# A change to a kernel

A Trainium2 kernel in raw Bass. Each change is traced through the code before it is run; then its result is given, and at the end why.

## The inputs

From the reference program:

~~~python
D_MODEL = 1024
BATCH = 1
SEQ = 512
DEPTH = 1
A_HEADS = 16
A_HEAD_DIM = 64
A_WIDTH = A_HEADS * A_HEAD_DIM
DILATED_PATTERNS = ((128, 1), (512, 4), (2048, 16))
N_BUCKETS = 32
MAX_EXACT = N_BUCKETS // 2
MAX_DISTANCE = 2048
M_HEADS = 4
M_WIDTH = 2 * D_MODEL
M_HEAD_DIM = M_WIDTH // M_HEADS
CONV_K = 4
QKV_BLOCK = 4
CHUNK = 64
EPS = 1e-6
N_IN = 4 * A_WIDTH + 3 * M_WIDTH + 2 * D_MODEL
SPLIT_POINTS = (A_WIDTH, 2 * A_WIDTH, 3 * A_WIDTH, 4 * A_WIDTH, 4 * A_WIDTH + M_WIDTH, 4 * A_WIDTH + 2 * M_WIDTH, 4 * A_WIDTH + 3 * M_WIDTH)
_first_inputs = first_inputs
_narrow_inputs = first_inputs
DEPTH_2 = 2
CTX_LEN = 256
GRID_W = 64
N_EVEN = (DEPTH_2 + 1) // 2
N_ODD = DEPTH_2 // 2
RET_HEADS = 4
RET_HEAD_DIM = D_MODEL // 8
RET_W = RET_HEADS * RET_HEAD_DIM
RET_CHUNK = 128
ROPE_BASE = 10000.0
ROPE_PAIRS = (RET_HEAD_DIM // 8, 3 * RET_HEAD_DIM // 16, 3 * RET_HEAD_DIM // 16)
CONV_CH = D_MODEL // 2
CONV_K_2 = 31
EVEN_IN = 4 * RET_W + 2 * CONV_CH
def setup_inputs(seed=0):
    out = dict(first_inputs(seed))
    for name, value in second_inputs(seed + 1).items():
        if name != "x":
            out[name + "_2"] = value
    return out
def setup_inputs(seed=0):
    import zlib
    import numpy as np
    out = dict(_drawn_inputs(seed))
    spreads = {}
    factors = {'conv_ln_w_2': 4.791, 'conv_ln_b_2': 4.601, 'c_ctx_2': 2.884}
    for name, (base, spread) in spreads.items():
        noise = np.random.default_rng([zlib.crc32(name.encode()), seed]).standard_normal(out[name].shape)
        drawn = base * np.exp(spread * noise) if base else spread * noise
        out[name] = jnp.asarray(drawn.astype(out[name].dtype))
    for name, factor in factors.items():
        out[name] = (out[name] * factor).astype(out[name].dtype)
    return out
~~~

## The kernel

This version passes the check below. Parts that the changes do not touch are left out, as marked.

~~~python
import math
from contextlib import ExitStack
import concourse.bass as bass
import numpy as np
from concourse import mybir
P = 128
S = 512
CTX = 256
D = 1024
KT = D // P
EPS = 1e-6
HB = (4, 5, 7, 6)
ROPE_PAIRS = (16, 24, 24)
TOEP = 2 * S - P
# ... lines 15 to 17 left out
SB, SO = (2, 2, 1, 0), (256, 0, 0, 0)
FF = 22
CW = S + 30
PW = S + 16
# ... lines 22 to 52 left out
        self.engine, self.sem, self.n = engine, sem, 0
# ... lines 54 to 63 left out
def body(nc, ctx, xt, ctxt, cols, blocks, bd_qk, bd_v, fold_w, fold_c, c_rows, rel, ada, pool_w, sg_w, sg_rows, square, hot,
# ... lines 65 to 68 left out
    def sem(name):
        if name not in sems:
            sems[name] = ctx.enter_context(nc.semaphore(name))
        return sems[name]
    raw = sb("raw", [P, 2, 2048])
    w_hi = sb("w_hi", [P, 2, 2048], F32R)
    w_lo = sb("w_lo", [P, 2, 2048], F32R)
    x_hi = sb("x_hi", [P, KT, S], F32R)
    x_lo = sb("x_lo", [P, KT, S], F32R)
# ... lines 78 to 82 left out
    coef = sb("coef", [P, 5, 8])
    ones = sb("ones", [P, P])
    sq = sb("sq", [P, 2, S])
    tt = sb("tt", [P, 2, S])
    vr = sb("vr", [P, 2, S])
    var, root = vr[:, 0, :], vr[:, 1, :]
    low = sb("low", [P, KT * S])
    def c1(name, j):
        return col[:, COL[name] + j:COL[name] + j + 1]
# ... lines 92 to 143 left out
    skew = nc.dram_tensor("skew", (16, S + P), F32, kind="Internal").ap()
    e1 = ExitStack()
    conv_c = sb("conv_c", [P, 4, S], stack=e1)
    conv_u = sb("conv_u", [P, 4, CW], stack=e1)
    q_r = sb("q_r", [P, 4, S], stack=e1)
    k_r = sb("k_r", [P, 4, S], stack=e1)
    v_r = sb("v_r", [P, 4, S], stack=e1)
    g_r = sb("g_r", [P, 4, S], stack=e1)
    k_x = sb("k_x", [P, 4, CTX], stack=e1)
    v_x = sb("v_x", [P, 2, S], stack=e1)
    rope_t = sb("rope_t", [P, 2, S], stack=e1)
    rope_u = sb("rope_u", [P, 2, CTX], stack=e1)
    diff_t = sb("diff_t", [P, TOEP], stack=e1)
    ahead = sb("ahead", [P, TOEP], stack=e1)
    behind = sb("behind", [P, TOEP], stack=e1)
    lg = sb("lg", [P, 48], stack=e1)
    e2 = ExitStack()
    c_hi = sb("c_hi", [P, KT, CTX], F32R, stack=e2)
    c_lo = sb("c_lo", [P, KT, CTX], F32R, stack=e2)
    e2.close()
    e2 = ExitStack()
    w_r = sb("w_r", [P, 6, S], stack=e2)
    decay = sb("decay", [P, TOEP], stack=e2)
# ... lines 167 to 172 stand in the diff
    hid_lo = sb("hid_lo", [P, FF, S], F32R, stack=f1)
    f1.close()
    o1 = ExitStack()
    pc = sb("pc", [P, 4, PW], stack=o1)
# ... lines 177 to 202 left out
    bank = [ctx.enter_context(nc.psum_tensor(f"bank{i}", [P, S], F32)) for i in range(8)]
    raw_in = [sem("raw_in0"), sem("raw_in1")]
    hi_done, lo_done, mm_done = sem("hi_done"), sem("lo_done"), sem("mm_done")
    ev_act, ev_dve = sem("ev_act"), sem("ev_dve")
    LEAD = 4
    evs = {"act": 0, "dve": 0}
    EV = {}
# ... lines 210 to 217 left out
        EV[name] = (by, dict(evs))
# ... lines 219 to 221 left out
    def upto(point):
        order = ["x_m", "mlstm", "att", "first", "ada", "even", "ffn0", "odd", "end"]
        return order.index(point) <= order.index(stop)
# ... lines 225 to 228 left out
    def _(sp):
        def stream(lo, hi):
            with sp.Fori((lo - 2) // 2, (hi - 2) // 2) as i:
                for s in range(2):
                    sp.wait_ge(lo_done, 2 * i + s + 1)
                    sp.dma_start(raw[:, s, :], blocks[ds(2 * i + s + 2, 1)].rearrange("a p n -> p (a n)"))\
                      .then_inc(raw_in[s], 16)
        for s in range(2):
            sp.dma_start(raw[:, s, :], blocks[s]).then_inc(raw_in[s], 16)
# ... lines 238 to 240 left out
        with sp.Fori(0, ADA // 2) as i:
            for s in range(2):
                n = 2 * i + s
                sp.wait_ge(lo_done, n + (a0 - 1))
                sp.dma_start(raw[:, s, :], blocks[ds(n + a0, 1)].rearrange("a p n -> p (a n)")).then_inc(raw_in[s], 16)
                for r in range(3):
                    sp.wait_ge(sem(f"ada_sum{r}"), n + 1)
                    sp.dma_start(ada_w[:, r, :], ada[ds(3 * n + r, 1)].rearrange("a p d -> p (a d)"))\
# ... lines 249 to 255 stand in the diff
          .then_inc(sem("out_sent"), 16)
        sp.wait_ge(sem("out_sent"), 16)
    @block.gpsimd
    def _(pool):
        with pool.Fori(0, blocks_here // 2) as i:
            for s in range(2):
                pool.wait_ge(hi_done, 2 * i + s + 1)
                pool.tensor_tensor(w_lo[:, s, :], raw[:, s, :], w_hi[:, s, :].bitcast(F32), ALU.subtract)\
                    .then_inc(lo_done, 1)
    @block.scalar
    def _(act):
        own = Tally(act, sem("act_own"))
        def split(n, s, after):
            act.wait_ge(raw_in[s], 16 * n + 16)
            act.wait_ge(mm_done, after)
            act.activation(w_hi[:, s, :], raw[:, s, :], ACT.Copy).then_inc(hi_done, 1)
        def stage(name, free, between=None):
            n0, g0, per = FIRST[name], GROUP0[name], PER[name]
            blocks_ = COUNT[name]
            def pair(i, last=False):
                for s in range(2):
                    if not (last and s == 1):
                        split(n0 // 2 + i + (s + 1) // 2, 1 - s, 1 + g0 + per * (2 * i + s))
                    if free:
                        for m in range(per):
                            act.wait_ge(mm_done, 2 + g0 + per * (2 * i + s) + m)
                            free(per * (2 * i + s) + m, (per * s + m) % 4, i)
                if between:
                    between(i)
            pairs = blocks_ // 2
            whole = pairs - 1 if name == LAST else pairs
            if whole > 1:
                with act.Fori(0, whole) as i:
                    pair(i)
            elif whole == 1:
                pair(0)
            if name == LAST:
                pair(whole, last=True)
        act.sem_inc(ev_act, LEAD)
        act.sem_inc(sem("xc_ready"), 4)
        for k in range(0, KT, 4):
            act.dma_start(pb[:, k:k + 4, :], xt[:, k:k + 4, :]).then_inc(sem(f"x_in{k}"), 16)
        act.dma_start(col[:, :], cols).then_inc(sem("consts"), 16)
        act.dma_start(sq_c[:, :, :], square[:, 0:2, :]).then_inc(sem("consts"), 16)
        act.dma_start(neg, square[:, 2, :]).then_inc(sem("consts"), 16)
        act.dma_start(fold[:, :, :, :], fold_w).then_inc(sem("fold_in"), 16)
# ... lines 302 to 325 stand in the diff
                    act.activation(dst[:, k, :n], tt[:, k % 2, :n], ACT.Copy).then_inc(sem("xh_ready"), 1)
# ... lines 327 to 337 stand in the diff
            act.activation(conv_in[:, b, 3:3 + S], bank[b][:, :], ACT.Copy).then_inc(ev_act, 1)
        def x_m_silu(i):
            for b in range(4):
                act.wait_ge(sem("conv_done"), 4 + 4 * i + b + 1)
                act.activation(x_c[:, ds(4 * i + b, 1), :], conv_out[:, b, :], ACT.Silu).then_inc(sem("xc_ready"), 1)
        act.wait_ge(sem("pad_ready"), 1)
        stage("x_m", x_m_free, x_m_silu)
        if not upto("mlstm"):
# ... lines 346 to 348 left out
        def query_key(h):
            for j in range(8):
                act.wait_ge(sem("qk_mm"), 8 * h + j + 1)
                dst = (q_t, k_t)[j // 4][:, j % 4, :]
# ... lines 353 to 360 left out
        own(act.activation(gb, ga, ACT.Exp, scale=-1.0))
        act.activation(ga, gb, ACT.Ln, bias=1.0).then_inc(sem("ln_ready"), 1)
        act.wait_ge(sem("bm_ready"), 1)
        act.activation(rows[32:36, :], root[32:36, :], ACT.Exp, scale=-1.0).then_inc(sem("rows_ready"), 1)
# ... lines 365 to 401 left out
                act.dma_start(c_x, c_rows[:, 0, :]).then_inc(sem("c_in"), 16)
                act.dma_start(c_ctx, c_rows[:, 1, :]).then_inc(sem("c_in"), 16)
# ... lines 404 to 406 left out
        act.wait_ge(sem("c_in"), 32)
# ... lines 408 to 414 left out
        def load_strip(h):
            src = bass.AP(skew.tensor, h * (S + P), [[1, P], [1, S]])
# ... lines 417 to 422 left out
        stage("k_a", lambda g, b, i: act.activation(k_a[:, ds(g, 1), :], bank[b][:, :], ACT.Copy).then_inc(ev_act, 1))
        stage("v_a", None)
        def pc_half(h):
# ... lines 426 to 428 left out
            act.activation(p_c[:, 0:S], bank[4][:, :], ACT.Copy).then_inc(sem("pc_act"), 1)
        for h in range(16):
# ... lines 431 to 434 left out
            for i in range(4):
                o = TRI_AT[i]
                last = act.activation(p_r[:, o:o + P * (i + 1)], s_r[:, o:o + P * (i + 1)], ACT.Exp,
                                      bias=stat(h, 1)[:, i:i + 1], accum_out=stat(h, 2)[:, i:i + 1])
# ... lines 439 to 445 left out
        stage("z_a", lambda g, b, i: act.activation(z_a[:, ds(g, 1), :], bank[b][:, :], ACT.Silu).then_inc(ev_act, 1))
        for c in range(8):
            act.wait_ge(sem("yz_f"), c + 1)
            act.activation(yz_hi[:, c, :], tt[:, c % 2, :], ACT.Copy).then_inc(sem("yz_h"), 1)
        act.wait_ge(sem("yz_l"), 8)
        act.dma_start(res, xt).then_inc(sem("res_in"), 16)
        def gate_b(g, more=0):
            return col[:, ds(g + (COL["gate_b"] + more), 1)]
        stage("gate_a", lambda g, b, i: act.activation(gate[:, ds(g, 1), :], bank[b][:, :], ACT.Sigmoid, bias=gate_b(g)).then_inc(ev_act, 1))
        stage("w_pa", None)
        act.wait_ge(ev_dve, LEAD + EV["gate_m"][1]["dve"])
        def merged_hi(i):
            for b in range(4):
                act.wait_ge(sem("mrg"), 4 * i + b + 1)
# ... lines 460 to 472 stand in the diff
        if not upto("even"):
# ... lines 474 to 483 stand in the diff
            if b >= 2:
                act.wait_ge(sem("u_made"), b - 1)
            act.activation(sq[:, b % 2, :], bank[b][:, :], ACT.Sigmoid).then_inc(ev_act, 1)
        stage("b_e", b_free)
        def swapped(scale):
            def free(src, to, other):
                act.activation(to, src, ACT.Copy, scale=scale)
                act.activation(other[0:64], src[64:P], ACT.Copy, scale=scale)
# ... lines 492 to 494 left out
        stage("q_r", lambda g, b, i: q_swap(bank[b][:, :], q_r[:, g, :], g_r[:, g, :]).then_inc(ev_act, 1))
        k_swap = swapped(1.0)
        def k_free(g, b, i):
            h = g // 2
            if g % 2 == 0:
                k_swap(bank[b][:, :], k_r[:, h, :], v_r[:, h, :]).then_inc(ev_act, 1)
            else:
                swap = v_x[:, :, :].rearrange("p a (b n) -> p (a b) n", n=CTX)[:, h, :]
                k_swap(bank[b][:, :CTX], k_x[:, h, :], swap).then_inc(ev_act, 1)
        stage("k_r", k_free)
        def v_free(g, b, i):
            if g == 0:
                act.wait_ge(sem("roped"), 12)
            s, t = g // 6, g % 6
            dst = v_r[:, t, 256 * s:256 * s + 256] if t < 4 else v_x[:, t - 4, 256 * s:256 * s + 256]
            act.activation(dst, bank[b][:, 0:256], ACT.Copy).then_inc(ev_act, 1)
        stage("v_r", v_free)
        own(act.activation(lg[:, 8:16], col[:, COL["decay"]:COL["decay"] + 8], ACT.Abs))
# ... lines 513 to 550 stand in the diff
        def ffn(i):
            norm(lambda k: res[:, k, :], shift=shift(48 * i + 24), after=("even_out", "odd_out")[i])
            before = EV[f"up{i}"][1]["dve"]
            n0, g0 = FIRST[f"up{i}"], GROUP0[f"up{i}"]
            with act.Fori(0, FF // 2) as j:
                for s in range(2):
# ... lines 557 to 559 left out
                    act.wait_ge(ev_dve, LEAD + before + n - 1)
                    act.activation(sq[:, s, :], bank[2 * s][:, :], ACT.Silu).then_inc(ev_act, 1)
                    act.wait_ge(ev_dve, LEAD + before + n + 1)
                    act.activation(hid_hi[:, ds(n, 1), :], tt[:, s, :], ACT.Copy).then_inc(sem("hid_h"), 1)
# ... lines 564 to 574 left out
        stage("pool", lambda g, b, i: act.activation(pc[:, g, 8:8 + S], bank[b][:, :], ACT.Copy).then_inc(ev_act, 1))
        stage("u_s", lambda g, b, i: act.activation(u_s[:, g, :], bank[b][:, :], ACT.Gelu).then_inc(ev_act, 1))
        stage("v_s", lambda g, b, i: act.activation(v_s[:, b, 256 * (g // 4):256 * (g // 4) + 256], bank[b][:, 0:256], ACT.Gelu)
              .then_inc(ev_act, 1))
        for g in range(4):
            act.wait_ge(sem("pool_mm"), g + 1)
            act.activation(x_hi[:, g, :], bank[4 + g % 2][:, :], ACT.Copy, scale=c1("pool_scale", g)).then_inc(sem("omix_hi"), 1)
        act.wait_ge(sem("sg_var"), 1)
        act.activation(bn[:, :, 8:9], bn[:, :, 7:8], ACT.Sqrt).then_inc(sem("sg_root"), 1)
        for g in range(4):
            act.wait_ge(sem("omix_f"), g + 1)
            act.activation(x_hi[:, 4 + g, :], tt[:, g % 2, :], ACT.Copy).then_inc(sem("omix_hi"), 1)
        stage("odd_out", None)
# ... lines 588 to 594 stand in the diff
        norms = [0, 0]
        def ada_sums(name, i, s):
            n, early = 2 * i + (ADA_AT[name] + s), ADA_AT[name] < 8
            dve.wait_ge(sem("ada_kept"), n + 1)
            for r in range(2 if early else 0):
                dve.wait_ge(sem(f"ada_in{r}"), 16 * n + 16)
                dve.wait_ge(sem("ada_ctx"), 2 * n + r + 1)
                dve.tensor_tensor_reduce(spare, ada_w[:, r, :], c_ctx, 1.0, 0.0, ALU.mult, ALU.add,
# ... lines 603 to 618 left out
        def stage(name, free):
            g0, per = GROUP0[name], PER[name]
            blocks_ = COUNT[name]
            def pair(i):
                for s in range(2):
                    if name in ADA_AT:
                        ada_sums(name, i, s)
                    if free:
                        for m in range(per):
                            dve.wait_ge(mm_done, 2 + g0 + per * (2 * i + s) + m)
                            free(per * (2 * i + s) + m, (per * s + m) % 4, i)
            if blocks_ > 2:
                n0 = own.n
                with dve.Fori(0, blocks_ // 2) as i:
                    pair(i)
# ... lines 634 to 647 stand in the diff
                    dve.scalar_tensor_tensor(tt[:, k % 2, :n], src(k), scale(k), root[:, :n], ALU.mult, ALU.mult)\
                       .then_inc(sem("t_ready"), 1)
                if k and into is None:
                    dve.wait_ge(sem("xh_ready"), 8 * w + k)
                    if shift is None:
                        dve.tensor_tensor(dst[1][:, k - 1, :n], tt[:, (k - 1) % 2, :n], dst[0][:, k - 1, :n].bitcast(F32), ALU.subtract)\
                           .then_inc(sem("xl_ready"), 1)
                    else:
# ... lines 656 to 664 stand in the diff
        dve.memset(ones[:, :], 1.0).then_inc(sem("ones_ready"), 1)
        dve.wait_ge(sem("consts"), 48)
        norm(lambda k: pb[:, k, :], lambda k: c1("g_in", k))
# ... lines 668 to 680 left out
        def values_out(i, b):
            g = 4 * i + b
            dve.wait_ge(sem("vg_mm"), 4 + g + 1)
            for half in range(2):
                src = bank[4 + 2 * (b % 2) + half]
                part = src[:, 0:272].rearrange("p (t n) -> p t n", n=136)
                dst = v_m[:, 2 * half:2 * half + 2, ds(g * P, P)]
                dve.tensor_copy(dst, part[:, :, 0:P])
                acc = g_tok[:, 2 * half:2 * half + 2, :]
                step = dve.tensor_tensor(acc, acc, part[:, :, P:136], ALU.add)
# ... lines 691 to 693 left out
            dve.sem_inc(sem("vg_done"), 1)
        n0 = own.n
        with dve.Fori(0, 4) as i:
            own.n = n0 + 20 * i
            for b in range(5):
# ... lines 699 to 703 left out
                dve.wait_ge(ev_act, LEAD + g + 1)
# ... lines 705 to 707 left out
                for tap in range(1, 4):
                    step = dve.scalar_tensor_tensor(y, conv_in[:, b, tap:tap + S], cw(g, tap), y, ALU.mult, ALU.add)
# ... lines 710 to 712 left out
        own.n = n0 + 20 * 4
        if not upto("mlstm"):
            dve.sem_inc(sem("out_ready"), 1)
# ... lines 716 to 782 left out
            dve.sem_inc(sem("out_ready"), 1)
# ... lines 784 to 808 left out
        for h in range(16):
# ... lines 810 to 813 left out
            for i in range(4):
                o, n = TRI_AT[i], P * (i + 1)
                src = bank[SB[i]][:, SO[i]:SO[i] + n]
# ... lines 817 to 827 left out
        if not upto("first"):
            dve.sem_inc(sem("out_ready"), 1)
            return
        stage("z_a", None)
        for c in range(9):
            if c < 8:
                dve.wait_ge(ev_act, LEAD + EV["gate_a"][1]["act"])
# ... lines 835 to 846 left out
        dve.wait_ge(ev_dve, LEAD + EV["gate_m"][1]["dve"])
        n0 = own.n
        with dve.Fori(0, 2) as i:
            own.n = n0 + 4 * i
            for b in range(4):
# ... lines 852 to 854 left out
                dve.wait_ge(ev_act, LEAD + EV["gate_m"][1]["act"] + g + 1)
                own(dve.tensor_tensor(tt[:, b % 2, :], gate[:, ds(g, 1), :], pb[:, ds(g, 1), :], ALU.mult))
                dve.tensor_tensor(merged[:, ds(g, 1), :], merged[:, ds(g, 1), :], tt[:, b % 2, :], ALU.add).then_inc(sem("mrg"), 1)
            for b in range(4):
                g = 4 * i + b
                dve.wait_ge(sem("mrg_hi"), g + 1)
                dve.tensor_tensor(yz_lo[:, ds(g, 1), :], merged[:, ds(g, 1), :], yz_hi[:, ds(g, 1), :].bitcast(F32), ALU.subtract)\
                   .then_inc(sem("mrg_lo"), 1)
        own.n = n0 + 8
        dve.wait_ge(sem("res_in"), 16)
# ... lines 865 to 875 stand in the diff
        own(dve.tensor_tensor(mod_c[:, :], mod_c[:, :], col[:, b0:b0 + 16], ALU.add))
        for j, (m0, w0, who) in enumerate(((8, 0, 0), (32, 8, 0), (56, 16, 0), (80, 24, 0), (8, 0, 1))):
            w0 += COL["norm_w"]
# ... lines 879 to 893 stand in the diff
            last = dve.tensor_tensor(conv_u[:, b, 15:15 + S], conv_u[:, b, 15:15 + S], sq[:, b % 2, :], ALU.mult)
            last.then_inc(sem("u_made"), 1)
        def convolve(c0):
            w = COL["conv2_w"]
            dve.wait_ge(sem("u_made"), c0 + 2)
            for c in (c0, c0 + 1):
                last = dve.tensor_scalar(conv_c[:, c, :], conv_u[:, c, 0:S], col[:, w + 31 * c:w + 31 * c + 1], None, ALU.mult)
# ... lines 901 to 910 left out
            dve.sem_inc(sem("conv_made"), 2)
        def rope(x, other, table):
            own(dve.tensor_tensor(x, x, table[:, 0, :], ALU.mult))
            own(dve.tensor_tensor(other, other, table[:, 1, :], ALU.mult))
            dve.tensor_tensor(x, x, other, ALU.add).then_inc(sem("roped"), 1)
        convolve(0)
        dve.wait_ge(sem("rope_in"), 32)
        for h in range(4):
            dve.wait_ge(ev_act, LEAD + EV["q_r"][1]["act"] + h + 1)
            rope(q_r[:, h, :], g_r[:, h, :], rope_t)
        for h in range(4):
            dve.wait_ge(ev_act, LEAD + EV["k_r"][1]["act"] + 2 * h + 2)
# ... lines 923 to 927 left out
        own(dve.tensor_scalar(lg[:, 0:8], col[:, COL["decay"]:COL["decay"] + 8], 0.0, None, ALU.min))
        own(dve.tensor_tensor(lg[:, 0:8], lg[:, 0:8], lg[:, 8:16], ALU.subtract))
        for j in range(2):
            dve.tensor_scalar(lg[:, 24 + 4 * j:28 + 4 * j], lg[:, 0:4], float(CTX - P * j), None, ALU.mult)
            dve.tensor_scalar(lg[:, 32 + 4 * j:36 + 4 * j], lg[:, 4:8], float(S - 1 + P * j), None, ALU.mult)
        own(dve.tensor_scalar(lg[:, 40:44], lg[:, 4:8], -1.0, None, ALU.mult))
        dve.wait_ge(sem("diff_in"), 16)
# ... lines 935 to 978 stand in the diff
        add_gated("even_out", 16)
        if not upto("ffn0"):
            dve.sem_inc(sem("out_ready"), 1)
            return
        def ffn(i):
            dve.wait_ge(ev_dve, LEAD + EV[f"up{i}"][1]["dve"])
            norm(lambda k: res[:, k, :], lambda k: coef[:, 2 * i + 1, k:k + 1], shift=shift(48 * i + 24))
            g0, before = GROUP0[f"up{i}"], EV[f"up{i}"][1]
            with dve.Fori(0, FF // 2) as j:
                for s in range(2):
                    n = 2 * j + s
                    dve.wait_ge(mm_done, 3 + g0 + 2 * n)
                    dve.wait_ge(ev_act, LEAD + before["act"] + n + 1)
                    dve.wait_ge(sem("hid_l"), FF * i + n + 1)
                    dve.tensor_tensor(tt[:, s, :], bank[2 * s + 1][:, :], sq[:, s, :], ALU.mult).then_inc(ev_dve, 1)
# ... lines 994 to 1004 left out
        dve.sem_inc(sem("hid_l"), 2)
        ffn(0)
        if not upto("odd"):
            dve.sem_inc(sem("out_ready"), 1)
# ... lines 1009 to 1011 left out
        dve.sem_inc(sem("pad3_ready"), 1)
        dve.wait_ge(ev_dve, LEAD + EV["pool"][1]["dve"])
        norm(lambda k: res[:, k, :], lambda k: coef[:, 2, k:k + 1], shift=shift(48))
        dve.wait_ge(sem("odd_in"), 64)
        for g, w in enumerate((2, 4, 8, 16)):
            dve.wait_ge(ev_act, LEAD + EV["pool"][1]["act"] + g + 1)
            src, n = pc[:, g, :], PW
            for step in range(g + 1):
                dst = (pool_a, pool_b)[step % 2][:, g, :]
                n -= 1 << step
                own(dve.tensor_tensor(dst[:, 0:n], src[:, 0:n], src[:, (1 << step):(1 << step) + n], ALU.add))
                src = dst
            own(dve.tensor_tensor(src[:, 8 - w // 2:8 - w // 2 + S], src[:, 8 - w // 2:8 - w // 2 + S], inv_t[:, g, :], ALU.mult))
            dve.tensor_tensor(pc[:, g, 8:8 + S], src[:, 8 - w // 2:8 - w // 2 + S], pc[:, g, 8:8 + S], ALU.subtract).then_inc(sem("m_ready"), 1)
        for t in range(4):
            dve.wait_ge(ev_act, LEAD + EV["v_s"][1]["act"] + 5 + t)
# ... lines 1028 to 1030 left out
        dve.sem_inc(sem("sg_var"), 1)
# ... lines 1032 to 1037 left out
        for t in range(4):
# ... lines 1039 to 1041 left out
            dve.tensor_tensor(v, v, sg_r[:, 1, :], ALU.add).then_inc(sem("v_norm"), 1)
        for g in range(4):
# ... lines 1044 to 1047 left out
            own(dve.tensor_tensor(t3, bank[6 + g % 2][:, :].rearrange("p (n q) -> p n q", q=P),
                                  sg_r[:, 2, P * g:P * g + P].unsqueeze(1).to_broadcast([P, 4, P]), ALU.add))
            dve.tensor_tensor(tt[:, g % 2, :], tt[:, g % 2, :], u_s[:, g, :], ALU.mult).then_inc(sem("omix_f"), 1)
            dve.wait_ge(sem("omix_hi"), 5 + g)
            dve.tensor_tensor(x_lo[:, 4 + g, :], tt[:, g % 2, :], x_hi[:, 4 + g, :].bitcast(F32), ALU.subtract).then_inc(sem("omix_lo"), 1)
        add_gated("odd_out", 64)
        if not upto("end"):
# ... lines 1055 to 1062 stand in the diff
        pe.sem_inc(mm_done, 1)
        pe.sem_inc(sem("vg_mm"), 4)
        def three(dst, wh, wl, xh, xl, first, last):
            pe.matmul(dst, wh, xh, start=first, stop=False)
            pe.matmul(dst, wh, xl, start=False, stop=False)
            return pe.matmul(dst, wl, xh, start=False, stop=last)
        def bank_free(name, i, g):
            by, before = EV[name]
            if by == "act":
                pe.wait_ge(ev_act, LEAD + before["act"] + g - 3)
            else:
                pe.wait_ge(ev_dve, LEAD + before["dve"] + g - 3)
        def begin(name):
            pe.wait_ge(ev_act, LEAD + EV[name][1]["act"])
            pe.wait_ge(ev_dve, LEAD + EV[name][1]["dve"])
        def stage(name, xh=x_hi, xl=x_lo, kts=KT, behind_by_one=None, ready=None):
            n0, per = FIRST[name], PER[name]
            blocks_ = COUNT[name]
            begin(name)
            def pair(i):
                for s in range(2):
                    pe.wait_ge(lo_done, n0 + 2 * i + s + 1)
                    wh = w_hi[:, s, :].rearrange("p (k n) -> p k n", k=kts)
                    wl = w_lo[:, s, :].rearrange("p (k n) -> p k n", k=kts)
                    for m in range(per):
# ... lines 1088 to 1094 stand in the diff
                        last.then_inc(mm_done, 1)
                        if behind_by_one and b:
                            behind_by_one(i, b - 1)
                if behind_by_one:
                    behind_by_one(i, 3)
            if blocks_ > 2:
                with pe.Fori(0, blocks_ // 2) as i:
                    pair(i)
            else:
                pair(0)
        def norm(n=S):
            v = norms[0]
            if v:
                pe.wait_ge(sem("var_ready"), v)
            for k in range(KT):
                pe.wait_ge(sem("sq_ready"), 8 * v + k + 1)
                pe.matmul(bank[4][:, :n], ones[:, :], sq[:, k % 2, :n], start=(k == 0), stop=(k == KT - 1))\
                  .then_inc(sem("sq_used"), 1)
            norms[0] += 1
        pe.wait_ge(sem("ones_ready"), 1)
        norm()
        def x_m_values(i, b):
# ... lines 1117 to 1119 left out
            pe.wait_ge(ev_act, LEAD + g + 1)
# ... lines 1121 to 1125 left out
        pe.sem_inc(sem("vg_done"), 2)
        stage("x_m", behind_by_one=x_m_values, ready=(sem("xl_ready"), 0))
# ... lines 1128 to 1274 left out
            last.then_inc(sem("yt_mm"), 1)
        stage("gate_a")
        pe.wait_ge(sem("yz_l"), 8)
        stage("w_pa", yz_hi, yz_lo)
# ... lines 1279 to 1288 stand in the diff
        stage("q_r")
        begin("k_r")
        for s in range(2):
            pe.wait_ge(lo_done, FIRST["k_r"] + s + 1)
            wh = w_hi[:, s, :].rearrange("p (k n) -> p k n", k=KT)
            wl = w_lo[:, s, :].rearrange("p (k n) -> p k n", k=KT)
# ... lines 1295 to 1302 left out
        for s in range(2):
            pe.wait_ge(lo_done, FIRST["v_r"] + s + 1)
            wh = w_hi[:, s, :].rearrange("p (k n) -> p k n", k=KT)
            wl = w_lo[:, s, :].rearrange("p (k n) -> p k n", k=KT)
            for t in range(6):
                bank_free("v_r", 0, 6 * s + t)
                d = bank[(6 * s + t) % 4][:, 0:256]
                ah, al = (x_hi, x_lo) if t < 4 else (c_hi, c_lo)
                c = slice(P * (t % 4), P * (t % 4) + P)
                for k in range(KT):
# ... lines 1313 to 1345 stand in the diff
            norm()
            name = f"up{i}"
            begin(name)
            n0, before = FIRST[name], EV[name][1]
            with pe.Fori(0, FF // 2) as j:
                for s in range(2):
                    n = 2 * j + s
                    pe.wait_ge(lo_done, n + (n0 + 1))
                    for m in range(2):
                        pe.wait_ge((ev_act, ev_dve)[m], n + (LEAD + before[("act", "dve")[m]] - 1))
# ... lines 1356 to 1366 left out
            with pe.Fori(0, 4) as j:
                for b in range(2):
                    pe.wait_ge(ev_dve, 2 * j + (LEAD + before + b - 1))
# ... lines 1370 to 1380 left out
        stage("pool", ready=(sem("xl_ready"), 32))
# ... lines 1382 to 1447 left out
def weight_blocks(v):
# ... lines 1449 to 1452 left out
    w_in, even, odd = v["w_in"][0], v["even_w_in_2"][0], v["odd_w_in_2"][0]
# ... lines 1454 to 1476 left out
def lay_out(v):
# ... lines 1478 to 1482 left out
    ada = v["ada_w_2"].transpose(0, 2, 1).reshape(96, P, D)
    order = [m for n in range(8) for m in (2 * n, 2 * n + 1, 16 + n)] + list(range(24, 96))
    ada = ada[order]
# ... lines 1486 to 1506 left out
~~~

## The check

Each version is built for the chip and then run in the instruction-level simulator with its race detector on. The run must end, and the outputs must be finite and agree with the reference within bounds. A version can fail by a data race, a semaphore race, a deadlock, NaN or inf, wrong values, a read of memory that it has not written, or a refusal by the build. The simulator fills memory that was never written with NaN and refuses most reads of bytes that still belong to an earlier tile.

## Change 1, to the kernel above

~~~diff
--- before.py
+++ after.py
@@ -167,6 +167,11 @@
     decay_x = sb("decay_x", [P, 2, S], stack=e2)
     e2.close()
     e1.close()
+    root_c = k_x[:, 0, :]
+    conv_f = conv_u[:, :, :].rearrange("p a b -> p (a b)")
+    DECAY = (decay[:, :], conv_f[:, 0:TOEP])
+    DECAY_X = (decay_x[:, :, :], conv_f[:, TOEP:TOEP + 2 * S].rearrange("p (a n) -> p a n", n=S))
+    c_mean, c_root = rope_t[:, 0, :], rope_t[:, 1, :]
     c_in = g_r[:, :, :].rearrange("p a (b n) -> p (a b) n", n=CTX)
     f1 = ExitStack()
     hid_hi = sb("hid_hi", [P, FF, S], F32R, stack=f1)
@@ -249,7 +254,7 @@
                       .then_inc(sem(f"ada_in{r}"), 16)
         if not upto("even"): return
         stream(a0 + ADA, blocks_here)
-        sp.wait_ge(sem("out_ready"), 1)
+        sp.wait_ge(sem("out_ready"), 1 if stop != "end" else 8)
         if not upto("end"):
             return
         sp.dma_start(out.rearrange("(k p) n -> p k n", p=P), low[:, :].rearrange("p (k n) -> p k n", n=S))\
@@ -302,24 +307,23 @@
         act.dma_start(fold_b[:, :, :, :], fold_c).then_inc(sem("fold_in"), 16)
         act.dma_start(v_w[:, :, 0:P], bd_v).then_inc(sem("bd_in"), 16)
         norms = [0, 0]
-        def norm(src, n=S, shift=None, dst=x_hi, after=None, first_split=False):
-            v, w = norms
+        def root_of(src, n=S, after=None, ready=None, var=var, root=root):
+            v = norms[0]
             for k in range(KT):
                 if v or k >= 2:
                     act.wait_ge(sem("sq_used"), 8 * v + k - 1)
                 if after:
                     act.wait_ge(ev_dve, LEAD + EV[after][1]["dve"] + k + 1)
+                if ready:
+                    act.wait_ge(ready, k + 1)
                 act.activation(sq[:, k % 2, :n], src(k), ACT.Square).then_inc(sem("sq_ready"), 1)
             act.wait_ge(sem("sq_used"), 8 * v + 8)
             act.activation(var[:, :n], bank[4][:, :n], ACT.Ln, scale=1.0 / D, bias=EPS).then_inc(sem("var_ready"), 1)
             act.wait_ge(sem("var_ready"), v + 1)
             act.activation(root[:, :n], var[:, :n], ACT.Exp, scale=-0.5).then_inc(sem("root_ready"), 1)
             norms[0] += 1
-            if first_split:
-                act.wait_ge(raw_in[0], 16)
-                act.activation(w_hi[:, 0, :], raw[:, 0, :], ACT.Copy).then_inc(hi_done, 1)
-            if dst is None:
-                return
+        def upper(n=S, shift=None, dst=x_hi):
+            w = norms[1]
             for k in range(KT):
                 act.wait_ge(sem("t_ready"), 8 * w + k + 1)
                 if shift is None:
@@ -327,11 +331,17 @@
                 else:
                     act.activation(dst[:, k, :n], tt[:, k % 2, :n], ACT.Identity, bias=shift(k)).then_inc(sem("xh_ready"), 1)
             norms[1] += 1
+        def norm(src, shift=None, after=None, ready=None):
+            root_of(src, after=after, ready=ready)
+            upper(shift=shift)
         def x_tile(k):
             if k % 4 == 0:
                 act.wait_ge(sem(f"x_in{k}"), 16)
             return pb[:, k, :]
-        norm(x_tile, first_split=True)
+        root_of(x_tile)
+        act.wait_ge(raw_in[0], 16)
+        act.activation(w_hi[:, 0, :], raw[:, 0, :], ACT.Copy).then_inc(hi_done, 1)
+        upper()
         def x_m_free(g, b, i):
             act.wait_ge(sem("conv_done"), 4 * i + b + 1)
             act.wait_ge(sem("vg_mm"), 4 * i + b + 1)
@@ -460,13 +470,16 @@
                 act.activation(yz_hi[:, ds(4 * i + b, 1), :], merged[:, ds(4 * i + b, 1), :], ACT.Copy).then_inc(sem("mrg_hi"), 1)
         stage("gate_m", lambda g, b, i: act.activation(gate[:, ds(g, 1), :], bank[b][:, :], ACT.Sigmoid, bias=gate_b(g, 8)).then_inc(ev_act, 1),
               merged_hi)
+        act.wait_ge(sem("mrg_lo"), 8)
+        act.dma_start(c_in, ctxt).then_inc(sem("ctx_in"), 16)
         stage("w_out", None)
+        act.wait_ge(sem("ctx_in"), 16)
+        root_of(lambda k: c_in[:, k, :], n=CTX, var=k_x[:, 1, :], root=root_c)
         act.wait_ge(sem("ada_sum2"), 1 + ADA)
-        norm(lambda k: res[:, k, :], dst=None, after="w_out")
+        root_of(lambda k: res[:, k, :], after="w_out")
         if not upto("ada"):
             return
         act.wait_ge(sem("mod_ready"), 1)
-        act.dma_start(c_in, ctxt).then_inc(sem("ctx_in"), 16)
         act.dma_start(rope_t[:, :, :], rope_x).then_inc(sem("rope_in"), 16)
         act.dma_start(rope_u[:, :, :], rope_c).then_inc(sem("rope_in"), 16)
         act.dma_start(diff_t[:, :], diff).then_inc(sem("diff_in"), 16)
@@ -474,10 +487,8 @@
             return
         def shift(m0, who=0):
             return lambda k: (mod_c if who else mod)[:, m0 + k:m0 + k + 1]
-        act.wait_ge(sem("ctx_in"), 16)
-        norm(lambda k: c_in[:, k, :], n=CTX, shift=shift(0, 1), dst=c_hi)
-        act.wait_ge(sem("x1_ready"), 1)
-        norm(lambda k: res[:, k, :], shift=shift(0))
+        upper(n=CTX, shift=shift(0, 1), dst=c_hi)
+        norm(lambda k: res[:, k, :], shift=shift(0), ready=sem("x1_ready"))
         act.wait_ge(sem("pad2_ready"), 1)
         stage("a_e", lambda g, b, i: act.activation(conv_u[:, b, 15:15 + S], bank[b][:, :], ACT.Copy).then_inc(ev_act, 1))
         def b_free(g, b, i):
@@ -513,38 +524,46 @@
         own(act.activation(lg[:, 16:24], lg[:, 8:16], ACT.Exp, scale=-1.0))
         act.activation(lg[:, 8:16], lg[:, 16:24], ACT.Ln, bias=1.0).then_inc(sem("lg_ln"), 1)
         stage("g_r", lambda g, b, i: act.activation(g_r[:, g, :], bank[b][:, :], ACT.Silu).then_inc(ev_act, 1))
-        for h in range(4):
+        for c in range(4):
+            act.wait_ge(sem("conv_made"), 4)
+            if c >= 2:
+                act.wait_ge(sem("csq_mm"), c - 1)
+            act.activation(sq[:, c % 2, :], conv_c[:, c, :], ACT.Square).then_inc(sem("csq"), 1)
+        def decays(h):
             act.wait_ge(sem("decay_arg"), h + 1)
-            own(act.activation(decay[:, :], decay[:, :], ACT.Exp))
+            own(act.activation(DECAY[h % 2], DECAY[h % 2], ACT.Exp))
             for j in range(2):
-                own(act.activation(decay_x[:, j, :], diff_t[:, S - P:], ACT.Exp, scale=lg[:, h:h + 1], bias=lg[:, 24 + 4 * j + h:25 + 4 * j + h]))
+                own(act.activation(DECAY_X[h % 2][:, j, :], diff_t[:, S - P:], ACT.Exp, scale=lg[:, h:h + 1],
+                                   bias=lg[:, 24 + 4 * j + h:25 + 4 * j + h]))
                 if h or j:
                     act.wait_ge(sem("dx_used"), 2 * h + j)
                 act.activation(tt[:, 0, :], diff_t[:, S - P:], ACT.Exp, scale=lg[:, 40 + h:41 + h], bias=lg[:, 32 + 4 * j + h:33 + 4 * j + h])\
                    .then_inc(sem("dx_ready"), 1)
+        def mix_upper(h):
+            act.wait_ge(sem("mix_f"), h + 1)
+            act.activation(x_hi[:, h, :], tt[:, 1, :], ACT.Copy).then_inc(sem("mix_hi"), 1)
+        decays(0)
+        act.wait_ge(sem("cvar"), 1)
+        own(act.activation(c_root, c_root, ACT.Ln, bias=EPS))
+        act.activation(c_root, c_root, ACT.Exp, scale=-0.5).then_inc(sem("croot"), 1)
+        decays(1)
         for h in range(4):
+            if h < 2:
+                decays(h + 2)
             act.wait_ge(sem("y_out"), h + 1)
+            if h == 0:
+                act.wait_ge(sem("csq_mm"), 4)
+            act.activation(sq[:, h % 2, :], q_r[:, h, :], ACT.Square).then_inc(sem("ysq"), 1)
+            act.wait_ge(sem("c_norm"), h + 1)
+            own(act.activation(conv_c[:, h, :], conv_c[:, h, :], ACT.Silu, bias=c1("ln_b", h)))
+            act.activation(x_hi[:, 4 + h, :], conv_c[:, h, :], ACT.Copy).then_inc(sem("cmix_hi"), 1)
             if h:
-                act.wait_ge(sem("mix_lo"), h)
-            act.activation(sq[:, h % 2, :], q_r[:, h, :], ACT.Square).then_inc(sem("ysq"), 1)
+                mix_upper(h - 1)
             act.wait_ge(sem("ysq_mm"), h + 1)
             act.activation(var[:, :], bank[7][:, :], ACT.Ln, scale=1.0 / P, bias=EPS).then_inc(sem("yvar"), 1)
             act.wait_ge(sem("yvar"), h + 1)
             act.activation(root[:, :], var[:, :], ACT.Exp, scale=-0.5).then_inc(sem("yroot"), 1)
-            act.wait_ge(sem("mix_f"), h + 1)
-            act.activation(x_hi[:, h, :], tt[:, 0, :], ACT.Copy).then_inc(sem("mix_hi"), 1)
-        for c in range(4):
-            act.wait_ge(sem("conv_made"), 2 * (c // 2) + 2)
-            if c >= 2:
-                act.wait_ge(sem("csq_mm"), c - 1)
-            act.activation(sq[:, c % 2, :], conv_c[:, c, :], ACT.Square).then_inc(sem("csq"), 1)
-        act.wait_ge(sem("cvar"), 1)
-        own(act.activation(root[:, :], var[:, :], ACT.Ln, bias=EPS))
-        act.activation(root[:, :], root[:, :], ACT.Exp, scale=-0.5).then_inc(sem("croot"), 1)
-        for c in range(4):
-            act.wait_ge(sem("c_norm"), c + 1)
-            own(act.activation(conv_c[:, c, :], conv_c[:, c, :], ACT.Silu, bias=c1("ln_b", c)))
-            act.activation(x_hi[:, 4 + c, :], conv_c[:, c, :], ACT.Copy).then_inc(sem("mix_hi"), 1)
+        mix_upper(3)
         stage("even_out", None)
         if not upto("ffn0"):
             return
@@ -588,7 +607,7 @@
         if not upto("end"):
             return
         ffn(1)
-        norm(lambda k: res[:, k, :], dst=None, after="down1")
+        root_of(lambda k: res[:, k, :], after="down1")
     @block.vector
     def _(dve):
         own = Tally(dve, sem("dve_own"))
@@ -634,14 +653,15 @@
                 assert own.n == n0, "no own waits in this loop"
             else:
                 pair(0)
-        def norm(src, scale, n=S, shift=None, dst=(x_hi, x_lo), into=None):
+        def norm(src, scale, n=S, shift=None, dst=(x_hi, x_lo), into=None, into_ready=None, root=root):
             v, w = norms
             dve.wait_ge(sem("root_ready"), v + 1)
             norms[0] += 1
             for k in range(KT + 1):
                 if k < KT:
                     if into is not None:
-                        last = dve.scalar_tensor_tensor(into(k), src(k), scale(k), root[:, :n], ALU.mult, ALU.mult)
+                        dve.scalar_tensor_tensor(into(k), src(k), scale(k), root[:, :n], ALU.mult, ALU.mult)\
+                           .then_inc(sem(into_ready), 1)
                         continue
                     if w or k >= 2:
                         dve.wait_ge(sem("xl_ready"), 8 * w + k - 1)
@@ -656,9 +676,7 @@
                         dve.scalar_tensor_tensor(dst[1][:, k - 1, :n], tt[:, (k - 1) % 2, :n], shift(k - 1),
                                                  dst[0][:, k - 1, :n].bitcast(F32), ALU.add, ALU.subtract)\
                            .then_inc(sem("xl_ready"), 1)
-            if into is not None:
-                own(last)
-            else:
+            if into is None:
                 norms[1] += 1
         dve.sem_inc(ev_dve, LEAD)
         dve.sem_inc(sem("conv_done"), 4)
@@ -865,11 +883,6 @@
         stage("w_out", lambda g, b, i: dve.tensor_tensor(res[:, ds(g, 1), :], bank[b][:, :], res[:, ds(g, 1), :], ALU.add)
               .then_inc(ev_dve, 1))
         dve.wait_ge(ev_dve, LEAD + EV["a_e"][1]["dve"])
-        norm(lambda k: res[:, k, :], lambda k: c1("g_out", k), into=lambda k: res[:, k, :])
-        dve.sem_inc(sem("x1_ready"), 1)
-        if not upto("ada"):
-            dve.sem_inc(sem("out_ready"), 1)
-            return
         dve.wait_ge(sem("ada_kept"), 1 + ADA)
         b0 = COL["ada_b"]
         own(dve.tensor_tensor(mod[:, :], mod[:, :], col[:, b0:b0 + 96], ALU.add))
@@ -879,15 +892,13 @@
             last = dve.scalar_tensor_tensor(coef[:, j, :], (mod_c if who else mod)[:, m0:m0 + 8], 1.0, col[:, w0:w0 + 8], ALU.add, ALU.mult)
         own(last)
         dve.sem_inc(sem("mod_ready"), 1)
-        if not upto("even"):
-            dve.sem_inc(sem("out_ready"), 1)
-            return
         def shift(m0, who=0):
             return lambda k: (mod_c if who else mod)[:, m0 + k:m0 + k + 1]
         own(dve.memset(conv_u[:, :, 0:15], 0.0))
         own(dve.memset(conv_u[:, :, 15 + S:CW], 0.0))
         dve.sem_inc(sem("pad2_ready"), 1)
-        norm(lambda k: c_in[:, k, :], lambda k: coef[:, 4, k:k + 1], n=CTX, shift=shift(0, 1), dst=(c_hi, c_lo))
+        norm(lambda k: c_in[:, k, :], lambda k: coef[:, 4, k:k + 1], n=CTX, shift=shift(0, 1), dst=(c_hi, c_lo), root=root_c)
+        norm(lambda k: res[:, k, :], lambda k: c1("g_out", k), into=lambda k: res[:, k, :], into_ready="x1_ready")
         norm(lambda k: res[:, k, :], lambda k: coef[:, 0, k:k + 1], shift=shift(0))
         for b in range(4):
             dve.wait_ge(ev_act, LEAD + EV["b_e"][1]["act"] + b + 1)
@@ -935,44 +946,62 @@
         dve.tensor_scalar(ahead[:, :], diff_t[:, :], 0.0, None, ALU.max)
         own(dve.tensor_scalar(behind[:, :], diff_t[:, :], 1.0, 0.0, ALU.add, ALU.min))
         dve.wait_ge(mm_done, 1 + GROUP0["g_r"])
-        for h in range(4):
-            if h:
-                dve.wait_ge(sem("yr_mm"), h)
-            own(dve.tensor_scalar(decay[:, :], ahead[:, :], lg[:, h:h + 1], None, ALU.mult))
-            own(dve.scalar_tensor_tensor(decay[:, :], behind[:, :], lg[:, 40 + h:41 + h], decay[:, :], ALU.mult, ALU.add))
+        def arguments(h):
+            d = DECAY[h % 2]
+            own(dve.tensor_scalar(d, ahead[:, :], lg[:, h:h + 1], None, ALU.mult))
+            own(dve.scalar_tensor_tensor(d, behind[:, :], lg[:, 40 + h:41 + h], d, ALU.mult, ALU.add))
             dve.sem_inc(sem("decay_arg"), 1)
-            for j in range(2):
-                dve.wait_ge(sem("dx_ready"), 2 * h + j + 1)
-                own(dve.tensor_tensor(decay_x[:, j, :], decay_x[:, j, :], tt[:, 0, :], ALU.add))
-                dve.sem_inc(sem("dx_used"), 1)
-            for j in range(6):
-                dve.wait_ge(sem("sr_mm"), 6 * h + j + 1)
-                m = decay[:, S - P - P * j:TOEP - P * j] if j < 4 else decay_x[:, j - 4, :]
-                dve.tensor_tensor(w_r[:, j, :], bank[4 + j % 2][:, :], m, ALU.mult).then_inc(sem("wr_done"), 1)
-            dve.wait_ge(sem("yr_mm"), h + 1)
+        def head_out(h):
+            dve.wait_ge(sem("wr_used"), 6 * h + 6)
             dve.tensor_copy(q_r[:, h, :], bank[6][:, :]).then_inc(sem("y_out"), 1)
-        for h in range(4):
-            dve.wait_ge(ev_act, LEAD + EV["g_r"][1]["act"] + 4)
+        def head_norm(h):
             dve.wait_ge(sem("ysq"), h + 1)
             own(dve.tensor_tensor(q_r[:, h, :], q_r[:, h, :], g_r[:, h, :], ALU.mult))
             dve.wait_ge(sem("yroot"), h + 1)
-            dve.tensor_tensor(tt[:, 0, :], q_r[:, h, :], root[:, :], ALU.mult).then_inc(sem("mix_f"), 1)
+            if h:
+                dve.wait_ge(sem("mix_lo"), h)
+            dve.tensor_tensor(tt[:, 1, :], q_r[:, h, :], root[:, :], ALU.mult).then_inc(sem("mix_f"), 1)
             dve.wait_ge(sem("mix_hi"), h + 1)
-            dve.tensor_tensor(x_lo[:, h, :], tt[:, 0, :], x_hi[:, h, :].bitcast(F32), ALU.subtract).then_inc(sem("mix_lo"), 1)
-        dve.wait_ge(sem("mix_lo"), 4)
+            dve.tensor_tensor(x_lo[:, h, :], tt[:, 1, :], x_hi[:, h, :].bitcast(F32), ALU.subtract).then_inc(sem("mix_lo"), 1)
+        def conv_lower(c):
+            dve.wait_ge(sem("cmix_hi"), 1 + c)
+            dve.tensor_tensor(x_lo[:, 4 + c, :], conv_c[:, c, :], x_hi[:, 4 + c, :].bitcast(F32), ALU.subtract).then_inc(sem("cmix_lo"), 1)
+        arguments(0)
         dve.wait_ge(sem("csq_mm"), 4)
-        own(dve.tensor_scalar(tt[:, 0, :], bank[4][:, :], 1.0 / 512, None, ALU.mult))
-        own(dve.tensor_tensor(tt[:, 1, :], tt[:, 0, :], tt[:, 0, :], ALU.mult))
-        own(dve.scalar_tensor_tensor(var[:, :], bank[5][:, :], 1.0 / 512, tt[:, 1, :], ALU.mult, ALU.subtract))
-        dve.sem_inc(sem("cvar"), 1)
-        dve.wait_ge(sem("croot"), 1)
-        for c in range(4):
-            own(dve.tensor_tensor(conv_c[:, c, :], conv_c[:, c, :], tt[:, 0, :], ALU.subtract))
-            dve.scalar_tensor_tensor(conv_c[:, c, :], conv_c[:, c, :], c1("ln_w", c), root[:, :], ALU.mult, ALU.mult)\
+        own(dve.tensor_scalar(c_mean, bank[6][:, :], 1.0 / 512, None, ALU.mult))
+        own(dve.tensor_tensor(tt[:, 1, :], c_mean, c_mean, ALU.mult))
+        dve.scalar_tensor_tensor(c_root, bank[7][:, :], 1.0 / 512, tt[:, 1, :], ALU.mult, ALU.subtract).then_inc(sem("cvar"), 1)
+        arguments(1)
+        dve.wait_ge(ev_act, LEAD + EV["g_r"][1]["act"] + 4)
+        for h in range(4):
+            for j in range(2):
+                dve.wait_ge(sem("dx_ready"), 2 * h + j + 1)
+                own(dve.tensor_tensor(DECAY_X[h % 2][:, j, :], DECAY_X[h % 2][:, j, :], tt[:, 0, :], ALU.add))
+                dve.sem_inc(sem("dx_used"), 1)
+            if h:
+                head_out(h - 1)
+            for j in range(6):
+                dve.wait_ge(sem("sr_mm"), 6 * h + j + 1)
+                if h:
+                    dve.wait_ge(sem("wr_used"), 6 * (h - 1) + j + 1)
+                m = DECAY[h % 2][:, S - P - P * j:TOEP - P * j] if j < 4 else DECAY_X[h % 2][:, j - 4, :]
+                dve.tensor_tensor(w_r[:, j, :], bank[j][:, :], m, ALU.mult).then_inc(sem("wr_done"), 1)
+            if h < 2:
+                dve.wait_ge(sem("wr_done"), 6 * h + 6)
+                arguments(h + 2)
+            if h == 0:
+                dve.wait_ge(sem("croot"), 1)
+            own(dve.tensor_tensor(conv_c[:, h, :], conv_c[:, h, :], c_mean, ALU.subtract))
+            dve.scalar_tensor_tensor(conv_c[:, h, :], conv_c[:, h, :], c1("ln_w", h), c_root, ALU.mult, ALU.mult)\
                .then_inc(sem("c_norm"), 1)
-        for c in range(4):
-            dve.wait_ge(sem("mix_hi"), 5 + c)
-            dve.tensor_tensor(x_lo[:, 4 + c, :], conv_c[:, c, :], x_hi[:, 4 + c, :].bitcast(F32), ALU.subtract).then_inc(sem("mix_lo"), 1)
+            if h >= 1:
+                conv_lower(h - 1)
+            if h >= 2:
+                head_norm(h - 2)
+        head_out(3)
+        head_norm(2)
+        conv_lower(3)
+        head_norm(3)
         def add_gated(name, m0):
             stage(name, lambda g, b, i: dve.scalar_tensor_tensor(res[:, ds(g, 1), :], bank[b][:, :], mod[:, ds(g + m0, 1)],
                                                                  res[:, ds(g, 1), :], ALU.mult, ALU.add).then_inc(ev_dve, 1))
@@ -1055,8 +1084,7 @@
             dve.sem_inc(sem("out_ready"), 1)
             return
         ffn(1)
-        norm(lambda k: res[:, k, :], lambda k: c1("g_final", k), into=lambda k: res[:, k, :])
-        dve.sem_inc(sem("out_ready"), 1)
+        norm(lambda k: res[:, k, :], lambda k: c1("g_final", k), into=lambda k: res[:, k, :], into_ready="out_ready")
     @block.tensor
     def _(pe):
         norms = [0, 0]
@@ -1088,7 +1116,7 @@
                         b = (per * s + m) % 4
                         bank_free(name, i, per * (2 * i + s) + m)
                         for k in range(kts):
-                            if ready and s == m == 0:
+                            if ready and s == m == 0 and k < (ready + (KT,))[2]:
                                 pe.wait_ge(ready[0], ready[1] + k + 1)
                             last = three(bank[b][:, :], wh[:, k, P * m:P * m + P], wl[:, k, P * m:P * m + P],
                                          xh[:, k, :], xl[:, k, :], k == 0, k == kts - 1)
@@ -1279,10 +1307,10 @@
         stage("gate_m")
         stage("w_out", yz_hi, yz_lo, ready=(sem("mrg_lo"), 0))
         begin("a_e")
+        norm(CTX)
         norm()
         if not upto("even"):
             return
-        norm(CTX)
         norm()
         stage("a_e", ready=(sem("xl_ready"), 16))
         stage("b_e")
@@ -1313,33 +1341,40 @@
                     last = three(d, ah[:, k, c], al[:, k, c], wh[:, k, :], wl[:, k, :], k == 0, k == KT - 1)
                 last.then_inc(mm_done, 1)
         stage("g_r")
-        pe.wait_ge(sem("roped"), 12)
-        begin("even_out")
-        for h in range(4):
-            for j in range(6):
-                if j >= 2:
-                    pe.wait_ge(sem("wr_done"), 6 * h + j - 1)
-                key = k_r[:, h, P * j:P * j + P] if j < 4 else k_x[:, h, P * (j - 4):P * (j - 4) + P]
-                pe.matmul(bank[4 + j % 2][:, :], key, q_r[:, h, :], start=True, stop=True).then_inc(sem("sr_mm"), 1)
-            pe.wait_ge(sem("wr_done"), 6 * h + 6)
-            if h:
-                pe.wait_ge(sem("y_out"), h)
-            for j in range(6):
-                v = v_r[:, j, P * h:P * h + P] if j < 4 else v_x[:, j - 4, P * h:P * h + P]
-                last = pe.matmul(bank[6][:, :], v, w_r[:, j, :], start=(j == 0), stop=(j == 5))
-            last.then_inc(sem("yr_mm"), 1)
-        for h in range(4):
+        pe.wait_ge(sem("conv_made"), 4)
+        for c in range(4):
+            pe.matmul(bank[6][:, :], ones[:, :], conv_c[:, c, :], start=(c == 0), stop=(c == 3))
+        for c in range(4):
+            pe.wait_ge(sem("csq"), c + 1)
+            pe.matmul(bank[7][:, :], ones[:, :], sq[:, c % 2, :], start=(c == 0), stop=(c == 3)).then_inc(sem("csq_mm"), 1)
+        def scores(h, j):
+            key = k_r[:, h, P * j:P * j + P] if j < 4 else k_x[:, h, P * (j - 4):P * (j - 4) + P]
+            pe.matmul(bank[j][:, :], key, q_r[:, h, :], start=True, stop=True).then_inc(sem("sr_mm"), 1)
+        def square_sum(h):
             pe.wait_ge(sem("ysq"), h + 1)
             if h:
                 pe.wait_ge(sem("yvar"), h)
             pe.matmul(bank[7][:, :], ones[:, :], sq[:, h % 2, :], start=True, stop=True).then_inc(sem("ysq_mm"), 1)
-        pe.wait_ge(sem("conv_made"), 4)
-        for c in range(4):
-            pe.matmul(bank[4][:, :], ones[:, :], conv_c[:, c, :], start=(c == 0), stop=(c == 3))
-        for c in range(4):
-            pe.wait_ge(sem("csq"), c + 1)
-            pe.matmul(bank[5][:, :], ones[:, :], sq[:, c % 2, :], start=(c == 0), stop=(c == 3)).then_inc(sem("csq_mm"), 1)
-        stage("even_out", ready=(sem("mix_lo"), 0))
+        pe.wait_ge(sem("roped"), 12)
+        begin("even_out")
+        for j in range(6):
+            scores(0, j)
+        pe.wait_ge(sem("cvar"), 1)
+        for h in range(4):
+            for j in range(6):
+                pe.wait_ge(sem("wr_done"), 6 * h + j + 1)
+                if h < 3:
+                    scores(h + 1, j)
+                if h and j == 0:
+                    pe.wait_ge(sem("y_out"), h)
+                v = v_r[:, j, P * h:P * h + P] if j < 4 else v_x[:, j - 4, P * h:P * h + P]
+                last = pe.matmul(bank[6][:, :], v, w_r[:, j, :], start=(j == 0), stop=(j == 5))
+                last.then_inc(sem("wr_used"), 1)
+            if h:
+                square_sum(h - 1)
+        square_sum(3)
+        pe.wait_ge(sem("cmix_lo"), 4)
+        stage("even_out", ready=(sem("mix_lo"), 0, 4))
         if not upto("ffn0"):
             return
         def ffn(i):
~~~

### Trace

**Step 1. The hunks in order.**
- Aliases: `root_c`=`k_x[:,0,:]`; `DECAY`/`DECAY_X` slot 1 inside `conv_u`; `c_mean`/`c_root` in `rope_t`.
- SP: the final wait on `out_ready` becomes 8.
- ACT: `norm` splits into `root_of` and `upper`. The `c_in` load moves before `w_out`, guarded by `mrg_lo` 8. The context root moves before the `ada_sum2` wait. `x1_ready` is counted per tile.
- ACT retention part: squares of `conv_c` come first, then `decays(h)` runs ahead, with `mix_upper` and `cmix_hi`.
- DVE: `norm` gains `into_ready` and `root`. The modulation vectors and context norm come before the residual norm. The retention loop becomes `arguments`, `head_out`, `head_norm`, `conv_lower`.
- PE: `ready` gains a limit; `norm(CTX)` comes first; the convolution sums use banks 6 and 7; scores use banks 0 to 5 one head ahead; `wr_used` is new.

**Step 2. Sizes of the aliases.** `conv_f` has 4·542 = 2168 elements. Slot 1 uses 896 + 1024 = 1920, so it fits. `k_x[:,0,:]` has 256 columns and is used with `n=CTX`=256. `rope_t` rows are 512 wide. All are fp32 in SBUF, so both engines may use them.

**Step 3. Early `c_in` load and early squares.** `c_in` is `g_r`. Does `g_r` share bytes with `yz_hi`, `yz_lo`, `ada_w` or `c_x`, all still in use during `w_out`? The allocations of all but `g_r` are in left-out lines, so this stays open. The same holds for `sq`, now written before `act.wait_ge(sem("ada_sum2"), 1 + ADA)`: where `spare`, `c_x` and `c_ctx` live is not printed. No finding can rest on either.

**Step 4. Norm counters.** ACT order of roots is x (v=0), context (1), residual (2), residual again (3). PE runs `norm()`, `norm(CTX)`, `norm()`, `norm()`. DVE waits `root_ready` 1, 2, 3, 4 for x, context, into, coef 0. These agree. `upper` uses w=0, 1, 2 on both sides. For the context, ACT needs `mod_ready`, which DVE gives before its context norm, and `root_ready` 3 needs only ACT and PE. No cycle stands here.

ACT overwrites `root` for v=3 only after `sq_used` 32, hence after `x1_ready` 8, hence after DVE's last read of the old root. The same chain orders DVE's later read of `res` after its own write, so dropping `own(last)` is covered. At the end, eight completed tiles raise `out_ready` to 8 and SP waits for 8.

**Step 5. Convolution statistics.** PE waits `conv_made` 4, sums into bank 6, then squares into bank 7. ACT's c=2 waits `csq_mm` 1, c=3 waits 2, protecting the two `sq` slots. DVE reads banks 6 and 7 after `csq_mm` 4. PE first reuses bank 6 after `cvar` 1, which the second bank read increments; bank 7 is reused later still. `rope_t` is overwritten by DVE after its rope reads, each closed by `own`. `conv_u` is overwritten by `arguments(1)` after `csq_mm` 4, which follows `conv_made` 4.

**Step 6. Score and value ring.** PE writes banks 0 to 5 for head 0, then per j waits `wr_done` 6h+j+1, refills bank j with head h+1, and multiplies `w_r[:,j]`. For h=1, j=0 DVE waits `sr_mm` 7 and `wr_used` 1. `head_out(0)` waits `wr_used` 6 and gives `y_out` 1 before DVE's first head-1 product, so PE's wait for `y_out` 1 is met. This ring moves by itself.

**Step 7. First trips of `decays`.** The one scratch `tt[:,0,:]` is handed over by
`if h or j: act.wait_ge(sem("dx_used"), 2 * h + j)`.
DVE raises `dx_used` only at the top of its head loop, twice per head.

- `decays(0)`: j=0 has no wait and gives `dx_ready` 1. j=1 waits `dx_used` 1, which DVE gives at h=0, j=0, after `cvar` and `arguments(1)`. Neither needs ACT beyond the squares and the `g_r` stage. It passes.
- ACT takes `cvar`, gives `croot` 1.
- `decays(1)`: `decay_arg` 2 is present. j=0 waits `dx_used` 2, given by DVE h=0, j=1. j=1 waits `dx_used` 3, which belongs to DVE h=1, j=0.

Can DVE finish h=0 while ACT stands there? It needs `sr_mm` 1 to 6 (PE), `wr_done` 6 (own) and `croot` 1 (already given). `conv_lower` and `head_norm` are skipped at h=0. So DVE enters h=1, reaches `dx_used` 3, receives `dx_ready` 4, and reaches `dx_used` 4.

**Step 8. The middle trip.** ACT enters its head loop at h=0 and first runs `decays(2)`:
- `decay_arg` 3 was given by DVE at the end of its h=0 (`arguments(2)`).
- j=0 waits `dx_used` 4: available. `dx_ready` becomes 5.
- j=1 waits `dx_used` 2·2+1 = 5.

The fifth increment is DVE's h=2, j=0. Is DVE able to leave h=1? Its h=1 body after the decay additions is: `head_out(0)` (`wr_used` 6, fine); six products (fine); `arguments(3)` (fine); subtraction and `c_norm` 2 (fine); then
`if h >= 1: conv_lower(h - 1)`, that is `conv_lower(0)`, whose first line is `dve.wait_ge(sem("cmix_hi"), 1 + c)` with c=0, a wait for `cmix_hi` 1.

`cmix_hi` is raised only by ACT in
`act.activation(x_hi[:, 4 + h, :], conv_c[:, h, :], ACT.Copy).then_inc(sem("cmix_hi"), 1)`,
which stands in ACT's h=0 trip after `decays(h + 2)`. ACT is inside that very call, waiting for `dx_used` 5.

So ACT waits for DVE to start h=2, and DVE cannot finish h=1 until ACT leaves `decays(2)`.

**Step 9. Could something release it?** `cmix_hi` is a name new in this change, so no unchanged hidden line raises it. `dx_used` appears with one increment, at `dve.sem_inc(sem("dx_used"), 1)`. A hidden head start on it would have made the old handover of `tt[:,0,:]` unprotected, and both retention loops are printed whole. The waits sit on in-order instruction streams, and neither engine can reach past its wait. PE finishes head 1's value products and stops at `square_sum(0)` waiting for `ysq` 1, which ACT also raises only after `decays(2)`. It offers no release.

**Step 10. Remaining places.** The `ready` tuple with limit 4 for `even_out` pairs with `cmix_lo` 4, and its counts are consistent. `mix_upper(3)` and the trailing DVE calls would balance if reached.

**Step 11. Weighing.** The open question of step 3 concerns unseen addresses and is only possible. The cycle of step 8 holds on every schedule: ACT at `dx_used` ≥ 5 with the value 4, DVE at `cmix_hi` ≥ 1 with the value 0. The forecast is a deadlock in the retention part, at the third head's decay.

Verdict before the run: it deadlocks (chance of passing: 3 in 100).

### Result

The version deadlocked.

~~~text
DeadlockException: Deadlock detected!
simulate(): machine quiescent with 44 timeline(s) still parked — deadlock:
  core 0 I-10201: parked on SemWait { wait: SyncWait { sync_type: semaphore, id: 191, ant_name: Some("ysq"), wait_mode: sem_ge_imm, wait_value: Some(1), wait_reg: None }, receive_overhead_ns: 29 }
  core 0 I-11660: parked on SemWait { wait: SyncWait { sync_type: semaphore, id: 103, ant_name: Some("lo_done"), wait_mode: sem_ge_reg, wait_value: None, wait_reg: Some("SP_tmp_170") }, receive_overhead_ns: 0 }
  core 0 I-1841: parked on SemWait { wait: SyncWait { sync_type: semaphore, id: 187, ant_name: Some("dx_used"), wait_mode: sem_ge_imm, wait_value: Some(5), wait_reg: None }, receive_overhead_ns: 8 }
[cut]
~~~

## Trying a fix

Step 8 found this fault. I-1841 is ACT parked on `dx_used` 5 inside `decays(2)`, while DVE's `conv_lower(0)` needs `cmix_hi` 1. I-10201 is PE parked on `ysq` 1 in `square_sum(0)`. The message is cut before DVE's line. A repair must place `decays(h + 2)` after both `cmix_hi` h+1 and `mix_upper(h - 1)`.

~~~diff
--- before.py
+++ after.py
@@ -549,6 +549,4 @@
         decays(1)
         for h in range(4):
-            if h < 2:
-                decays(h + 2)
             act.wait_ge(sem("y_out"), h + 1)
             if h == 0:
@@ -560,4 +558,6 @@
             if h:
                 mix_upper(h - 1)
+            if h < 2:
+                decays(h + 2)
             act.wait_ge(sem("ysq_mm"), h + 1)
             act.activation(var[:, :], bank[7][:, :], ACT.Ln, scale=1.0 / P, bias=EPS).then_inc(sem("yvar"), 1)
~~~

For h=0, `cmix_hi` 1 precedes `decays(2)`, so DVE passes `conv_lower(0)` and gives `dx_used` 5. For h=1, `cmix_hi` 2, `yroot` 1 and `mix_hi` 1 precede `decays(3)`, so `conv_lower(1)` and `head_norm(0)` finish and `dx_used` 7 arrives. `y_out` h+1 needs only `decays(h + 1)`, which has already run. All counts stay the same. The main risk is a race at the early `c_in` load or squares, likely only if left-out buffers share those bytes. Chance of passing: 80 in 100.

The patched version passed the check.

The run confirms that the cycle is gone with every wait kept; the patched version was not run on a chip. The patch cures the fault. ACT gives up starting `decays(h + 2)` before `y_out`, `c_norm` and `mix_f`. "A repair must place" in the try is too strong: reordering DVE's waits could also break the cycle. "`y_out` h+1 needs only `decays(h + 1)`" is false: `head_out(h)` also waits for PE's `wr_used` 6h+6, and from h=1 on it stands behind DVE's earlier `conv_lower(h - 1)`, which needs `cmix_hi` h. ACT has given that count in its previous trip, so the patch holds. The forecast's race risk was a guess at left-out lines.

## Why change 1 failed

The rule comes from the code: two waits on different engines can never be met when the only increment that each still needs stands, in program order, behind the other wait. Before the change, the loops that made and used the decays waited on no norm or convolution work, since that work stood in later loops on both engines. The Trainium skill's "Debugging Trainium Hangs" lists unsatisfiable semaphore waits as a cause of hangs, so a chip would hang too (not run).

The trace in hindsight. The forecast was right. Steps 8 and 9 decided it and hold. One sentence of step 4 is false as written: `root_ready` 3 needs DVE too, since ACT's `root_of(lambda k: res[:, k, :], after="w_out")` waits on `ev_dve`. DVE gives those counts in its `w_out` stage, before it waits for that root, so no cycle follows and the forecast is not affected. Step 3 rested on left-out allocations (`ada_w`, `c_x`, `spare`). The patched version leaves the early `c_in` load and the early squares in place and passed, which settles them for the simulator. The same pass supports the conclusions of steps 5, 6 and 10, whose lines it keeps.

To carry over. When a software pipeline makes one engine run a producer ahead through a reused scratch slot, write both engines' waits in program order for the first trips, and check that each slot release that a producer call waits for comes before any wait on work that the producer's engine does after that call.
